# A change to a kernel

A Trainium2 kernel in raw Bass. Each change is traced through the code before it is run; then its result is given, and at the end why.

## The inputs

From the reference program:

~~~python
D_MODEL = 1024
BATCH = 1
SEQ = 256
DEPTH = 1
RET_HEADS = 4
RET_QK_DIM = 128
RET_V_DIM = 256
RET_CHUNK = 128
ROPE_BASE = 10000.0
MOBA_HEADS = 8
MOBA_HEAD_DIM = 128
MOBA_BLOCK = 256
MOBA_TOPK = 3
MOBA_Q_CHUNK = 16
D_FF = 2816
CONV_WIDTH = 3
NORM_EPS = 1e-6
RET_QK = RET_HEADS * RET_QK_DIM
RET_V = RET_HEADS * RET_V_DIM
MOBA_W = MOBA_HEADS * MOBA_HEAD_DIM
IN_SPLITS = (RET_QK, RET_QK, RET_V, RET_V, MOBA_W, MOBA_W, MOBA_W)
D_IN = RET_QK * 2 + RET_V * 2 + MOBA_W * 3
kernel_name = "hybrid_retention_moba_convffn"
_drawn_inputs = setup_inputs
def setup_inputs(seed: int = 0) -> dict:
    key = jax.random.key(seed)
    ks = jax.random.split(key, 18)
    f32 = jnp.float32
    def nrm(k, shape, fan_in):
        return jax.random.normal(k, shape, f32) * (fan_in ** -0.5)
    def gain(k, shape):
        return 1.0 + 0.02 * jax.random.normal(k, shape, f32)
    def small(k, shape):
        return 0.02 * jax.random.normal(k, shape, f32)
    L = DEPTH
    return {
        "x": jax.random.normal(ks[0], (BATCH, SEQ, D_MODEL), f32),
        "attn_norm": gain(ks[1], (L, D_MODEL)),
        "w_in": nrm(ks[2], (L, D_MODEL, D_IN), D_MODEL),
        "ret_norm_gain": gain(ks[3], (L, RET_V)),
        "ret_norm_bias": small(ks[4], (L, RET_V)),
        "moba_q_gain": gain(ks[5], (L, MOBA_HEAD_DIM)),
        "moba_k_gain": gain(ks[6], (L, MOBA_HEAD_DIM)),
        "w_ret_o": nrm(ks[7], (L, RET_V, D_MODEL), RET_V),
        "w_moba_o": nrm(ks[8], (L, MOBA_W, D_MODEL), MOBA_W),
        "w_gate": nrm(ks[9], (L, D_MODEL, 2 * D_MODEL), D_MODEL),
        "b_gate": small(ks[10], (L, 2 * D_MODEL)),
        "w_out": nrm(ks[11], (L, D_MODEL, D_MODEL), D_MODEL),
        "ffn_norm": gain(ks[12], (L, D_MODEL)),
        "w_up": nrm(ks[13], (L, D_MODEL, 2 * D_FF), D_MODEL),
        "conv_w": nrm(ks[14], (L, CONV_WIDTH, 2 * D_FF), CONV_WIDTH),
        "conv_b": small(ks[15], (L, 2 * D_FF)),
        "w_down": nrm(ks[16], (L, D_FF, D_MODEL), D_FF),
    }
def setup_inputs(seed=0):
    import zlib
    import numpy as np
    out = dict(_drawn_inputs(seed))
    spreads = {}
    factors = {'attn_norm': 3.532,
     'ret_norm_gain': 8.0,
     'ret_norm_bias': 8.0,
     'moba_q_gain': 8.0,
     'moba_k_gain': 8.0,
     'b_gate': 8.0,
     'ffn_norm': 12.365,
     'conv_b': 12.013}
    for name, (base, spread) in spreads.items():
        noise = np.random.default_rng([zlib.crc32(name.encode()), seed]).standard_normal(out[name].shape)
        drawn = base * np.exp(spread * noise) if base else spread * noise
        out[name] = __import__('jax').numpy.asarray(drawn.astype(out[name].dtype))
    for name, factor in factors.items():
        out[name] = (out[name] * factor).astype(out[name].dtype)
    return out
~~~

## The kernel

This version passes the check below. Parts that the changes do not touch are left out, as marked.

~~~python
import math
import numpy as np
import concourse.bass as bass
from concourse import mybir
from contextlib import ExitStack
P = 128
SEQ, D = 256, 1024
NT = SEQ // P
KT = D // P
RET_HEADS, RET_QK, RET_V = 4, 128, 256
MOBA_HEADS, HEAD = 8, 128
D_FF = 2816
EPS = 1e-6
BLOCK_COLS = 512
HALF_ELEMS = 2048
SLOTS = 4
SHIFT = 8
UP_COLS = 256
UP_BLOCKS = D_FF // UP_COLS
DOWN_HALVES = D_FF // P // 2
WARM_UP = 7
X_PIECES = ((0, 1), (1, 2), (2, 4), (4, 8))
HEAD_CUTS = ((0, 1, 2, 3, 4), (0, 1, 2, 3, 4), (0, 2, 4), (0, 2, 4))
QK_SCALE = 1.0 / math.sqrt(HEAD)
MASKED = -3.0e38
# ... lines 26 to 32 stand in the diff
UNITS = {}
for _name, _count in (("inv_row", 1), ("ret_scores", 4), ("ret_out", 4), ("scores0", 4), ("scores1", 4),
                      ("moba_out0", 2), ("moba_out1", 2), ("h2_t0", 2), ("h2_t1", 2),
                      ("up_chan", 2)):
    UNITS[_name] = (sum(c for _, c in UNITS.values()), _count)
def unit(name, j):
    return UNITS[name][0] + j
COL_Q_GAIN, COL_K_GAIN, COL_RET_GAIN, COL_RET_BIAS, COL_GATE_BIAS, COL_CONV = 0, 1, 2, 10, 18, 34
CONV_COLS = 16 * UP_BLOCKS
COLS = COL_CONV + CONV_COLS
def hybrid_layer(nc, x, x_chan0, x_chan1, x_chan2, x_chan3, weights, gain_row_in, cols, ident_in, mask_in, rotary_in, decay_in, out):
    f32 = mybir.dt.float32
    f32r = mybir.dt.float32r
    u16 = mybir.dt.uint16
# ... lines 47 to 50 left out
    with ExitStack() as ctx:
        def sb(name, shape, dt=f32):
            return ctx.enter_context(nc.sbuf_tensor(name, shape, dt))
        def sem(name):
            return ctx.enter_context(nc.semaphore(name))
        raw = [sb(f"w_raw{r}", [P, HALF_ELEMS]) for r in range(SLOTS)]
        inv_x = sb("inv_x", [P, 2])
        h_hi = sb("h_hi", [P, KT, SEQ], f32r)
        h_lo = sb("h_lo", [P, KT, SEQ], f32r)
# ... lines 60 to 78 left out
        area = sb("area", [P, 8192])
        x_head = sb("xs", [P, 2 * KT + 2048])
        w_pair = [w_pair0, w_pair1, w_pair2, w_pair3]
        xs, gain_col = x_head[:, 2 * KT:], x_head[:, 0:KT]
# ... lines 83 to 86 left out
        cos_t = area[:, 0:256]
        sin_t = area[:, 256:512]
        rotary = area[:, 0:512]
        decay = area[:, 512:2048]
        ret_t = area[:, 0:2048].rearrange("p (k s) -> p k s", k=KT)
        gates = area[:, 0:2048].rearrange("p (k s) -> p k s", k=KT)
        qr_t = area[:, 2048:3072].rearrange("p (h s) -> p h s", h=RET_HEADS)
        kr_t = area[:, 3072:4096].rearrange("p (h s) -> p h s", h=RET_HEADS)
        v_r = [part[:, KT:2 * KT, :].rearrange("p (t h) d -> p t h d", t=NT) for part in (a_hi, a_lo)]
        ret_p = [part[:, 0:6, :].rearrange("p k s -> p (k s)").rearrange("p (h s) -> p h s", h=RET_HEADS)
                 for part in (a_hi, a_lo)]
        qm_t = area[:, 2048:4096].rearrange("p (h s) -> p h s", h=MOBA_HEADS)
        km_t = area[:, 4096:6144].rearrange("p (h s) -> p h s", h=MOBA_HEADS)
        g_t = area[:, 6144:8192].rearrange("p (k s) -> p k s", k=KT)
        v_m = area[:, 6144:8192].rearrange("p (g t d) -> p g t d", g=2, t=NT)
        probs_t = area[:, 2048:5120].rearrange("p (h s) -> p h s", h=MOBA_HEADS)
        gain_row = area[:, 5120:6144]
        PAD = 2
        u_in = area[:, 0:2 * 4 * (PAD + SEQ)].rearrange("p (b m s) -> p b m s", b=2, m=4)
        conv = area[:, 2064:2064 + 2048].rearrange("p (b m s) -> p b m s", b=2, m=4)
# ... lines 107 to 110 left out
        prod = area[:, 6144:7168].rearrange("p (b m s) -> p b m s", b=2, m=2)
        x_tok = xs[:, :].rearrange("p (t d) -> p t d", t=NT)
        x_t = xs[:, :].rearrange("p (k s) -> p k s", k=KT)
        hn_t = area[:, 2048:4096].rearrange("p (k s) -> p k s", k=KT)
        y_tok = ys[:, :].rearrange("p (t d) -> p t d", t=NT)
        qn = xs[:, :].rearrange("p (b t d) -> p b t d", b=2, t=NT)
        ret_probs = xs[:, 0:1536].rearrange("p (h s) -> p h s", h=4)
        probs = [xs[:, 0:1536].rearrange("p (h s) -> p h s", h=4),
                 ys[:, 0:1536].rearrange("p (h s) -> p h s", h=4)]
        merged = ys[:, :].rearrange("p (k s) -> p k s", k=KT)
        ret_planes = [area[:, 1024 * t:1024 * t + 1024].bitcast(u16) for t in range(NT)]
        ret_turned = [area[:, 2048 + 1024 * t:3072 + 1024 * t].bitcast(u16) for t in range(NT)]
        PAIR = 2 * 3 * P
        pair_planes = [[area[:, 3584:3584 + PAIR], area[:, 5120:5120 + PAIR]], [xs[:, 0:PAIR], area[:, 5120:5120 + PAIR]]]
        pair_turned = [[area[:, 4352:4352 + PAIR], area[:, 2048:2048 + PAIR]],
                       [xs[:, PAIR:2 * PAIR], area[:, 3584:3584 + PAIR]]]
        planes = [part.bitcast(u16).rearrange("p (t w c) -> p t w c", t=NT, w=2)
# ... lines 128 to 133 stand in the diff
        head_loaded = {(n, q): raw_loaded[n] if q == cuts[-2] else sem(f"head_loaded{n}{q}")
                       for n, cuts in enumerate(HEAD_CUTS) for q in cuts[:-1]}
        x_chan_loaded = [sem(f"x_chan_loaded{c}") for c in range(len(X_PIECES))]
        xg_hi_ready = sem("xg_hi_ready")
        xg_lo_ready = sem("xg_lo_ready")
        hn_ready = sem("hn_ready")
        warm_done = sem("warm_done")
        hi_ready = sem("hi_ready")
        lo_ready = sem("lo_ready")
        piece_hi = sem("piece_hi")
        piece_lo = sem("piece_lo")
        half_used = sem("half_used")
        bank_read = [sem(f"bank_read{s}") for s in range(2)]
# ... lines 147 to 158 left out
        h_ready = sem("h_ready")
# ... lines 160 to 187 left out
        pads_ready = sem("pads_ready")
        up_tok_ready = sem("up_tok_ready")
        up_in_ready = sem("up_in_ready")
        conv_gate_done = sem("conv_gate_done")
        silu_done = sem("silu_done")
        prod_ready = sem("prod_ready")
        a_hi_ready = sem("a_hi_ready")
        a_split = sem("a_split")
        piece_summed = sem("piece_summed")
        last_columns_added = sem("last_columns_added")
        out_ready = sem("out_ready")
        stored = sem("stored")
        planes_ready = sem("planes_ready")
# ... lines 201 to 206 stand in the diff
        gains_ready = sem("gains_ready")
        dve_step = sem("dve_step")
        pool_step = sem("pool_step")
        def ubank(u):
            return bank[4 + u % 4]
        def wait_unit_read(eng, u):
            eng.wait_ge(unit_read[u % 4], u // 4 + 1)
        def wait_bank_read(eng, b, j):
            eng.wait_ge(bank_read[b % 2], 2 * (b // 2) + j + 1)
        def block_bank(b, j):
            return bank[2 * (b % 2) + j]
        def value_bank(b, t):
            return (bank[6 + t] if b == V_R0 else block_bank(b, t))[:, :]
        def w_parts(n, r=None):
            r = n % SLOTS if r is None else r
            if isinstance(n, int):
                moving = n // 2 in TOKEN_BLOCKS or n >= DOWN_FIRST_HALF + 2
# ... lines 224 to 229 left out
        def _(sp):
            def load_quarters(n, q0):
                q1 = q0 + HEAD_CUTS[n][1]
                part = weights[n, 32 * q0:32 * q1, :].rearrange("g (s c) -> (g s) c", c=512 * (q1 - q0))
                sp.dma_start(raw[n][:, 512 * q0:512 * q1], part).then_inc(head_loaded[n, q0], 16)
            def load_x_chan(c, piece):
                k0, k1 = X_PIECES[c]
                a, z = 2 * KT + SEQ * k0 if k0 else 0, 2 * KT + SEQ * k1
                sp.dma_start(x_head[:, a:z], piece).then_inc(x_chan_loaded[c], 16)
# ... lines 239 to 249 left out
            for q in (0, 2):
                for n in (2, 3):
                    load_quarters(n, q)
                if q == 0:
                    for t in range(NT):
                        sp.dma_start(y_tok[:, t, :], x_view[:, t, :]).then_inc(x_loaded[t], 16)
            sp.dma_start(ident[:, :], ident_in).then_inc(ident_loaded, 16)
            for r in range(SLOTS):
                sp.wait_ge(lo_ready, r + 1)
                sp.dma_start(raw[r][:, :], weights[SLOTS + r]).then_inc(raw_loaded[r], 16)
                if r == 0:
                    sp.dma_start(rotary, rotary_in).then_inc(rotary_loaded, 16)
                if r == SLOTS - 1:
                    sp.dma_start(decay, decay_in).then_inc(tables_loaded, 16)
                    sp.dma_start(mask[:, :], mask_in).then_inc(tables_loaded, 16)
                    sp.dma_start(col[:, :], cols).then_inc(tables_loaded, 16)
            def turn_heads(q):
                for t in range(NT):
                    sp.wait_ge(planes_ready, 2 * q + t + 1)
                    if q == 2:
                        sp.wait_ge(heads_turned[1][0], 16)
                        sp.wait_ge(heads_turned[1][1], 16)
                    sp.dma_start(turned[q][:, t].rearrange("p w h s -> p (w h) s"),
                                 planes[q][:, t].rearrange("p w c -> p (w c)"), transpose=True)\
                        .then_inc(heads_turned[q][t], 16)
            def turn_pairs(g):
                for j in range(2):
                    sp.wait_ge(pair_planes_ready, 2 * g + j + 1)
                    if g:
                        sp.wait_ge(pair_was_turned[0][0], 16)
                    sp.dma_start(pair_turned[g][j].bitcast(u16).rearrange("p (b s) -> p b s", s=P),
# ... lines 281 to 286 stand in the diff
                    sp.dma_start(ret_turned[t][:, 1024 * c:1024 * c + 1024].rearrange("p (b s) -> p b s", s=P),
# ... lines 288 to 298 stand in the diff
                    turn_heads(HEAD_TURNS[n])
                if n in (LAST_TURN - 2, LAST_TURN):
                    turn_pairs(1 - (LAST_TURN - n) // 2)
            with sp.Fori((LAST_TURN + 1) // SLOTS - 1, ROUNDS) as i:
                for r in range(SLOTS):
                    sp.wait_ge(lo_ready, i * SLOTS + (r + 1))
                    sp.dma_start(raw[r][:, :], weights[i * SLOTS + (r + SLOTS)]).then_inc(raw_loaded[r], 16)
            for n in range(SLOTS * (ROUNDS + 1), HALVES):
                sp.wait_ge(lo_ready, n - SLOTS + 1)
                sp.dma_start(raw[n % SLOTS][:, :], weights[n]).then_inc(raw_loaded[n % SLOTS], 16)
            for q, (t, c0, c1) in enumerate(OUT_PIECES):
                sp.wait_ge(out_ready, q + 1)
                sp.dma_start(out_view[:, t, c0:c1], y_tok[:, t, c0:c1]).then_inc(stored, 16)
            sp.wait_ge(stored, 16 * len(OUT_PIECES))
        @block.gpsimd
        def _(pool):
# ... lines 315 to 319 left out
            def inv_sqrt(dst, src, factor, width):
                step(nc.gpsimd.tensor_scalar(dst, src, factor, EPS, ALU.mult, ALU.add))
                return nc.gpsimd.tensor_tensor(dst, dst, neg_half[:, 0:width], ALU.pow)
            def split_words(q):
                for t in range(NT):
                    wait_bank_read(pool, Q_M0 + q, t)
                    if q == 1:
                        pool.wait_ge(ret_planes_ready, NT)
                    elif q == 2:
                        pool.wait_ge(heads_turned[0][0], 16)
                        pool.wait_ge(heads_turned[0][1], 16)
                    elif q == 3:
                        pool.wait_ge(heads_joined, 2)
                    nc.gpsimd.tensor_copy(planes[q][:, t], qn[:, q % 2, t].bitcast(u16).rearrange("p (c w) -> p w c", w=2))\
                        .then_inc(planes_ready, 1)
            nc.gpsimd.memset(w_parts(SLOTS - 1)[1][:, 0:P].bitcast(f32), 0.0).then_inc(zeros_ready, 1)
            step(nc.gpsimd.memset(neg_half[:, :], -0.5))
# ... lines 337 to 342 stand in the diff
                wait_unit_read(pool, unit("ret_out", RET_HEADS - 1))
                nc.gpsimd.tensor_copy(ret_planes[t].rearrange("p (w c) -> p w c", w=2),
                                      y_tok[:, t, :].bitcast(u16).rearrange("p (c w) -> p w c", w=2))\
                    .then_inc(ret_planes_ready, 1)
            split_ret(0)
            for q in range(4):
                pool.wait_ge(sums_qk, 2 * (q + 1))
                inv_sqrt(inv_qk[:, q, :], ss_qk[:, q, :], 1.0 / HEAD, 8).then_inc(inv_qk_ready, 1)
                if q == 0:
                    split_ret(1)
                split_words(q)
                if q == 0:
                    pool.wait_ge(tables_loaded, 48)
# ... lines 356 to 358 left out
            for g in range(2):
                for j in range(2):
# ... lines 361 to 365 left out
                    part = (ys if g else xs)[:, PAIR * j:PAIR * j + PAIR]
                    nc.gpsimd.tensor_copy(pair_planes[g][j].bitcast(u16).rearrange("p (w c) -> p w c", w=2),
                                          part.bitcast(u16).rearrange("p (c w) -> p w c", w=2))\
# ... lines 369 to 382 left out
        def _(pe):
# ... lines 384 to 392 left out
            def token_half(out_banks, n, tiles, first, last):
                hi, lo = (w.rearrange("p (k c) -> p k c", k=4) for w in w_parts(n))
                for kk, t in [(kk, t) for kk in range(4) for t in range(NT)]:
                    k = tiles[kk]
                    s_hi, s_lo = (part[:, k, P * t:P * t + P] for part in (h_hi, h_lo))
# ... lines 398 to 402 left out
            def value_products(k):
                for b in (V_R0, V_R1):
                    n, kk = 2 * (k // 4) + b, k % 4
                    hi, lo = (w[:, 512 * kk:512 * kk + 512] for w in w_parts(n))
                    if b == V_R0:
# ... lines 408 to 411 left out
                    if b == V_R0:
                        pe.wait_ge(xg_lo_ready, k + 1)
                    for t in range(NT):
                        mm(value_bank(b, t), xg_lo[:, k, P * t:P * t + P], hi, start=False, stop=False)
                    if kk < 3:
                        pe.wait_ge(piece_lo, 2 * (3 * (k // 4) + kk) + b + 1)
                    else:
                        pe.wait_ge(lo_ready, n + 1)
                    for t in range(NT):
                        ins = mm(value_bank(b, t), xg_hi[:, k, P * t:P * t + P], lo, start=False, stop=(k == KT - 1))
                    if kk == 3:
                        ins.then_inc(half_used, 1)
            def token_block(b):
# ... lines 425 to 430 stand in the diff
                        .then_inc(half_used, 1)
            def channel_half(banks, n, slot, r_hi, r_lo, h):
                hi, lo = (w.rearrange("p (k c) -> p k c", k=4) for w in w_parts(n, slot))
                for m in range(4):
                    o = banks[m // 2][:, SEQ * (m % 2):SEQ * (m % 2) + SEQ]
                    for kk in range(4):
                        k = 4 * h + kk
                        s_hi, s_lo = hi[:, kk, P * m:P * m + P], lo[:, kk, P * m:P * m + P]
                        mm(o, s_hi, r_hi[:, k, :], start=(k == 0 and m % 2 == 0), stop=False)
                        mm(o, s_hi, r_lo[:, k, :], start=False, stop=False)
                        ins = mm(o, s_lo, r_hi[:, k, :], start=False, stop=(k == KT - 1 and m % 2 == 1))
                return ins
            def channel_block(b, r_hi, r_lo, between=None):
# ... lines 444 to 451 stand in the diff
                        .then_inc(half_used, 1)
                    if h == 0 and between:
                        between()
            def transposes(name, j, pieces):
                o = start_unit(name, j)
                for c, piece in enumerate(pieces):
                    ins = nc.tensor.transpose(o[:, P * c:P * c + P], piece, ident[:, :])
                ins.then_inc(unit_made, 1)
            pe.wait_ge(zeros_ready, 1)
            zeros = w_parts(SLOTS - 1)[1][:, 0:P]
            zeros_4 = zeros.unsqueeze(1).broadcast_to([P, 4, P])
            def keep_warm(count):
                for _ in range(count):
# ... lines 465 to 475 left out
            def tail_ret_scores():
                for h in range(RET_HEADS):
                    if h == 0:
                        wait_bank_read(pe, V_R0, 1)
# ... lines 480 to 489 left out
            def tail_ret_out():
                wait_bank_read(pe, V_R0, 1)
                wait_bank_read(pe, V_R1, 1)
                for h in range(RET_HEADS):
                    pe.wait_ge(ret_p_split, h + 1)
                    o = start_unit("ret_out", h)
                    v0, v1 = ([part[:, t, h, :] for part in v_r] for t in range(NT))
                    p0, p1, p2 = ([part[:, h, P * c:P * c + P] for part in ret_p] for c in range(3))
# ... lines 498 to 510 left out
            def tail_moba_out(g):
                pe.wait_ge(pairs_joined, 2 * g + 2)
                if g == 0:
                    wait_bank_read(pe, V_M0, 1)
                    wait_bank_read(pe, V_M1, 1)
                for j in range(2):
                    o = start_unit(f"moba_out{g}", j)
                    for i in range(2):
                        h = 4 * g + 2 * j + i
                        v0, v1 = (v_m[:, g, t, HEAD * (h % 4):HEAD * (h % 4) + HEAD] for t in range(NT))
                        mm(o[:, SEQ * i:SEQ * i + SEQ], v0, probs_t[:, h, 0:SEQ], start=(i == 0), stop=False)
                        ins = mm(o[:, SEQ * i + P:SEQ * i + SEQ], v1, probs_t[:, h, SEQ:SEQ + P],
                                 start=False, stop=(i == 1))
                    ins.then_inc(unit_made, 1)
            for k in range(KT):
                value_products(k)
                if k == 6:
# ... lines 528 to 536 stand in the diff
            token_block(K_M0)
            token_block(K_M1)
            token_block(V_M0)
            token_block(V_M1)
            tail_scores(0)
            channel_block(GATE_R0, h_hi, h_lo)
            tail_scores(1)
            channel_block(GATE_R1, h_hi, h_lo)
            pe.wait_ge(ret_split, 4)
            channel_block(RET_O0, a_hi, a_lo)
            channel_block(RET_O1, a_hi, a_lo, lambda: tail_moba_out(0))
            channel_block(GATE_M0, h_hi, h_lo, lambda: tail_moba_out(1))
            channel_block(GATE_M1, h_hi, h_lo)
            wait_unit_read(pe, unit("moba_out1", 1))
            channel_block(MOBA_O0, a_hi[:, KT:2 * KT], a_lo[:, KT:2 * KT])
            channel_block(MOBA_O1, a_hi[:, KT:2 * KT], a_lo[:, KT:2 * KT])
            def one_tile(o, n, t, kh, first, last, after=None):
                hi, lo = (w.rearrange("p (k c) -> p k c", k=4) for w in w_parts(n))
                for kk in range(4):
                    k = 4 * kh + kk
                    s_hi, s_lo = (part[:, k, P * t:P * t + P] for part in (h_hi, h_lo))
# ... lines 558 to 570 left out
            for t in range(NT):
                for q in range(4):
                    n, kh, c = 2 * OUT0 + q, q // 2, q % 2
                    if t == 0:
                        pe.wait_ge(lo_ready, n + 1)
                        pe.wait_ge(merged_split, 2 * kh + 2)
                        if kh == 0:
                            wait_bank_free(OUT0 + c)
                    ins = one_tile(block_bank(OUT0 + c, t)[:, :], n, t, kh, kh == 0, kh == 1)
# ... lines 580 to 585 left out
            for t in range(NT):
                wait_bank_read(pe, OUT0, t)
                o = block_bank(UP0, t)
                for h in range(2):
                    n = 2 * UP0 + h
# ... lines 591 to 598 left out
            def up_half(b, n, free, slot, jj, h):
                pe.wait_ge(lo_ready, n + 1)
                if h == 0:
                    pe.wait_ge(bank_read[jj], free)
                channel_half([bank[2 * jj], bank[2 * jj + 1]], n, slot, h_hi, h_lo, h).then_inc(half_used, 1)
            up_transposes(0)
            for h in range(2):
                up_half(UP0 + 1, 2 * UP0 + 2 + h, UP0, 2 + h, 1, h)
                if h == 0:
                    up_transposes(1)
            with pe.Fori(1, UP_BLOCKS // 2) as i:
                for jj in range(2):
                    for h in range(2):
                        up_half(UP0, i * 4 + (2 * UP0 + 2 * jj + h), i * 2 + UP0, 2 * jj + h, jj, h)
            for h in range(2):
                up_half(UP0 + UP_BLOCKS - 1, DOWN_FIRST_HALF - 2 + h, UP0 + UP_BLOCKS - 1, h, 0, h)
            for j in range(DOWN_HALVES):
# ... lines 616 to 620 left out
                if last:
                    for t, first, end in OUT_PIECES:
# ... lines 623 to 625 left out
                        if alone:
                            pe.wait_ge(bank_read[0], UP0 + UP_BLOCKS + 1)
# ... lines 628 to 646 left out
        def _(act):
            A = nc.scalar.activation
            nc.scalar.preload_act_table(ACT.Square)
            def split(n, r=None, count=None):
# ... lines 651 to 654 left out
                A(w_parts(n, r)[0], raw[r][:, :], ACT.Copy).then_inc(hi_ready, 1)
            def split_quarter(n, q):
# ... lines 657 to 659 left out
                A(w_parts(n)[0][:, c], raw[n][:, c], ACT.Copy).then_inc(piece_hi, 1)
            def xg_high(k):
                A(xg_hi[:, k, :], x_t[:, k, :], ACT.Identity, scale=gain_col[:, k:k + 1]).then_inc(xg_hi_ready, 1)
            for c, (k0, k1) in enumerate(X_PIECES):
                act.wait_ge(x_chan_loaded[c], 16)
                for k in range(k0, k1):
                    xg_high(k)
                    for b in (V_R0, V_R1):
                        split_quarter(2 * (k // 4) + b, k % 4)
                    if k == 5:
                        for t, scratch in enumerate((square_out, square_out2)):
                            act.wait_ge(x_loaded[t], 16)
                            A(scratch, y_tok[:, t, :], ACT.Square, accum_out=ss_x[:, t:t + 1]).then_inc(sums_x[t], 1)
            def copy_block(b, dst):
                for t in range(NT):
                    act.wait_ge(half_used, 2 * b + 2)
                    A(dst(t), block_bank(b, t)[:, :], ACT.Copy).then_inc(bank_read[b % 2], 1)
            def ret_values_high(b):
                for t in range(NT):
                    act.wait_ge(half_used, b + 3)
                    act.wait_ge(inv_x_ready, t + 1)
                    h = 2 * (b - V_R0)
                    A(v_r[0][:, t, h:h + 2, :], value_bank(b, t).rearrange("p (h d) -> p h d", h=2), ACT.Identity,
                      scale=inv_x[:, t:t + 1]).then_inc(v_hi_ready, 1)
            def ret_probs_high():
                for h in range(RET_HEADS):
                    wait_unit_read(act, unit("ret_scores", h))
                    A(ret_p[0][:, h, :], ret_probs[:, h, :], ACT.Copy).then_inc(ret_p_hi_ready, 1)
            def h_high():
                for kh in range(2):
                    k = slice(4 * kh, 4 * kh + 4)
                    if kh == 0:
                        act.wait_ge(hn_ready, 1)
                    else:
                        wait_unit_read(act, unit("inv_row", 0))
                    A(h_hi[:, k, :], hn_t[:, k, :], ACT.Copy).then_inc(h_hi_ready, 1)
            def join_words(dst, turned):
                return A(dst.bitcast(u16).rearrange("p h (s w) -> p w h s", w=2), turned, ACT.Copy)
            def scale_keys(g):
                act.wait_ge(gains_ready, 1)
                for t in range(NT):
                    act.wait_ge(heads_joined, 2 * JOIN_ORDER.index(2 + g) + t + 1)
                    part = km_t[:, 4 * g:4 * g + 4, P * t:P * t + P]
# ... lines 703 to 712 stand in the diff
                    act.wait_ge(sums_qk, 2 * (b - Q_M0))
                for t in range(NT):
                    for h in range(4):
                        ins = A(discard[:, 4 * t + h, :], block_bank(b, t)[:, HEAD * h:HEAD * h + HEAD], ACT.Square,
                                accum_out=ss_qk[:, b - Q_M0, 4 * t + h:4 * t + h + 1])
                    ins.then_inc(sums_qk, 1)
            def sigmoid_gates(b, first, bias):
                act.wait_ge(half_used, 2 * b + 2)
                for j in range(2):
                    if first == GATE_M0:
                        wait_bank_read(act, RET_O1, 1)
                    for i in range(2):
                        k = 4 * (b - first) + 2 * j + i
                        c = COL_GATE_BIAS + bias + k
                        ins = A(gates[:, k, :], block_bank(b, j)[:, SEQ * i:SEQ * i + SEQ], ACT.Sigmoid,
                                bias=col[:, c:c + 1])
                    ins.then_inc(bank_read[b % 2], 1)
# ... lines 730 to 735 left out
            def ret_scale():
                act.wait_ge(ret_joined, NT)
                for k in range(KT):
                    ins = A(ret_t[:, k, :], ret_t[:, k, :], ACT.Identity,
# ... lines 740 to 743 left out
            def ret_high(g):
                for j in range(2 * g, 2 * g + 2):
                    act.wait_ge(ret_gated, j + 1)
                    A(a_hi[:, 2 * j:2 * j + 2, :], ret_t[:, 2 * j:2 * j + 2, :], ACT.Copy).then_inc(ret_hi_ready, 1)
            def exps(g):
                act.wait_ge(neg_max_ready, g + 1)
                for j in range(4):
                    for c, (lo_c, hi_c) in enumerate(((0, P), (P, P + SEQ))):
                        i = 8 * g + 2 * j + c
                        ins = A(probs[g][:, j, lo_c:hi_c], probs[g][:, j, lo_c:hi_c], ACT.Exp, scale=QK_SCALE,
                                bias=neg_max[:, i:i + 1], accum_out=row_sum[:, i:i + 1])
                ins.then_inc(exp_done, 1)
            def attn_read(g):
                for j in range(2):
# ... lines 758 to 760 left out
                    A(a_hi[:, k:k + 2, :], ubank(u)[:, :].rearrange("p (m s) -> p m s", m=2), ACT.Copy)\
                        .then_inc(attn_hi_ready, 1)
            def merged_high(b):
                for j in range(2):
                    i = 2 * (b - MOBA_O0) + j
                    act.wait_ge(merged_ready, i + 1)
                    A(h_hi[:, 2 * i:2 * i + 2, :], merged[:, 2 * i:2 * i + 2, :], ACT.Copy).then_inc(merged_hi_ready, 1)
            def square_x2(t, c):
                wait_bank_read(act, OUT0 + c, t)
                A(y_tok[:, t, 512 * c:512 * c + 512], x_tok[:, t, 512 * c:512 * c + 512], ACT.Square,
                  accum_out=ss_x2[:, 2 * t + c:2 * t + c + 1]).then_inc(sums_x2, 1)
            def h2_high(t):
                for kh in range(2):
                    u = unit(f"h2_t{t}", kh)
                    act.wait_ge(unit_made, u + 1)
                    A(h_hi[:, 4 * kh:4 * kh + 4, P * t:P * t + P],
                      ubank(u)[:, :].rearrange("p (k s) -> p k s", k=4), ACT.Copy).then_inc(h2_hi_ready, 1)
            def up_tok_read(t):
                if t == 0:
                    act.wait_ge(up_summed, 1)
                else:
                    act.wait_ge(half_used, 2 * UP0 + 2)
                A(y_tok[:, t, 0:512], block_bank(UP0, t)[:, :], ACT.Copy).then_inc(up_tok_ready, 1)
            first = {
                V_R1: lambda: (ret_values_high(V_R0), ret_values_high(V_R1)),
                G_R0: lambda: silu_gates(G_R0), G_R1: lambda: silu_gates(G_R1),
                Q_M0: lambda: square_heads(Q_M0),
                Q_M1: lambda: square_heads(Q_M1), K_M0: lambda: square_heads(K_M0),
                K_M1: lambda: square_heads(K_M1),
                V_M1: lambda: copy_block(V_M1, lambda t: v_m[:, 1, t, :]),
# ... lines 791 to 797 left out
            second = {
                V_R1: h_high, G_R0: ret_probs_high,
                V_M0: lambda: (ret_high(0), ret_high(1)), V_M1: lambda: (scale_keys(1), exps(0)),
                GATE_R0: lambda: sigmoid_gates(GATE_R0, GATE_R0, 0),
            }
            for b in range(OUT0):
# ... lines 804 to 810 left out
                if b == K_M0:
                    ret_join()
                if b == K_M1:
                    ret_scale()
                if b == V_M0:
                    copy_block(V_M0, lambda t: v_m[:, 0, t, :])
# ... lines 817 to 819 left out
            split(2 * UP0)
            split(2 * UP0 + 1)
# ... lines 822 to 824 left out
            split(2 * UP0 + 2)
            h2_high(1)
            up_tok_read(0)
            split(2 * UP0 + 3)
            up_tok_read(1)
            def up_read(jj, used, conv_before, read, conv_col):
# ... lines 831 to 833 left out
                for j in range(2):
                    A(u_in[:, jj, 2 * j:2 * j + 2, PAD:PAD + SEQ],
                      bank[2 * jj + j][:, :].rearrange("p (m s) -> p m s", m=2), ACT.Copy)
                    for i in range(2):
                        m = 2 * j + i
                        ins = A(conv[:, jj, m, :], bank[2 * jj + j][:, SEQ * i:SEQ * i + SEQ], ACT.Identity,
                                scale=conv_col(4 * m + 2), bias=conv_col(4 * m + 3))
                    ins.then_inc(bank_read[jj], 1)
                up_silu(jj, read)
            def up_silu(jj, read):
                act.wait_ge(conv_gate_done, read)
                A(conv[:, jj, 0:2, :], conv[:, jj, 0:2, :], ACT.Silu).then_inc(silu_done, 1)
            def up_high(jj, k, ready):
                act.wait_ge(prod_ready, ready)
                A(a_hi[:, k, :], prod[:, jj, :, :], ACT.Copy).then_inc(a_hi_ready, 1)
            def up_chan_read():
                for t in range(NT):
                    if t == 1:
                        split(2 * UP0 + 4)
                        split(2 * UP0 + 5)
                    u = unit("up_chan", t)
                    act.wait_ge(unit_made, u + 1)
                    A(u_in[:, 0, :, PAD + P * t:PAD + P * t + P], ubank(u)[:, :].rearrange("p (m s) -> p m s", m=4),
                      ACT.Copy).then_inc(up_in_ready, 1)
                act.wait_ge(up_in_ready, NT)
                for j in range(2):
                    for m in (2 * j, 2 * j + 1):
                        c = COL_CONV + 4 * m
                        ins = A(conv[:, 0, m, :], u_in[:, 0, m, PAD:PAD + SEQ], ACT.Identity,
                                scale=col[:, c + 2:c + 3], bias=col[:, c + 3:c + 4])
                    ins.then_inc(bank_read[0], 1)
                up_silu(0, 1)
            nc.scalar.preload_act_table(ACT.Silu)
            up_chan_read()
            up_high(0, slice(0, 2), 1)
            up_read(1, 2 * UP0 + 4, None, 2, lambda c: col[:, COL_CONV + 16 + c:COL_CONV + 16 + c + 1])
            split(2 * UP0 + 6)
            up_high(1, slice(2, 4), 2)
            split(2 * UP0 + 7)
            with act.Fori(1, UP_BLOCKS // 2) as i:
                for jj in range(2):
                    up_read(jj, i * 4 + (2 * UP0 + 2 * jj + 2), i * 2 + (jj - 1),
                            i * 2 + (jj + 1), lambda c: col[:, bass.ds(i * 32 + (COL_CONV + 16 * jj + c), 1)])
                    r = 2 * jj
                    split(i * 4 + (2 * UP0 + 4 + r), r, i * 16 + 16 * ((2 * UP0 + 4) // SLOTS + 1))
                    up_high(jj, bass.ds(i * 4 + 2 * jj, 2), i * 2 + (jj + 1))
                    r = 2 * jj + 1
                    split(i * 4 + (2 * UP0 + 4 + r), r, i * 16 + 16 * ((2 * UP0 + 4) // SLOTS + 1))
# ... lines 882 to 888 left out
        def _(dve):
# ... lines 890 to 927 left out
            def h_low():
                for kh in range(2):
                    k = slice(4 * kh, 4 * kh + 4)
                    dve.wait_ge(h_hi_ready, kh + 1)
                    tt(h_lo[:, k, :], hn_t[:, k, :], h_hi[:, k, :].bitcast(f32), ALU.subtract).then_inc(h_ready, 1)
                dve.wait_ge(h_ready, 2)
            for c, (k0, k1) in enumerate(X_PIECES):
                dve.wait_ge(x_chan_loaded[c], 16)
                for k in range(k0, k1):
                    xg_low(k)
                    for b in (V_R0, V_R1):
                        if (k, b) == (4, V_R1):
# ... lines 940 to 945 left out
            def rotate(b):
# ... lines 947 to 950 left out
                for j in range(2):
                    ps = block_bank(b, j)[:, :].rearrange("p (h s) -> p h s", h=2)
# ... lines 953 to 955 left out
                    tt(tmp[half:P], ps[0:half], spread(sin_t, 0, half), ALU.mult).then_inc(bank_read[b % 2], 1)
            def rotate_sums(b):
                for j in range(2):
                    wait_bank_read(dve, b, j)
                    dst = rotated(b)[:, 2 * j:2 * j + 2, :]
                    tt(dst, dst, sine_parts(j), ALU.add).then_inc(rot_ready, 1)
# ... lines 962 to 974 left out
            def ret_values_low(b):
                for t in range(NT):
                    dve.wait_ge(v_hi_ready, 2 * (b - V_R0) + t + 1)
                    h = 2 * (b - V_R0)
                    stt(out=v_r[1][:, t, h:h + 2, :], in0=value_bank(b, t).rearrange("p (h d) -> p h d", h=2),
                        scalar=inv_x[:, t:t + 1], in1=v_r[0][:, t, h:h + 2, :].bitcast(f32),
                        op0=ALU.mult, op1=ALU.subtract).then_inc(bank_read[b % 2], 1)
# ... lines 982 to 1001 left out
            def qk_norm(b):
                q = b - Q_M0
# ... lines 1004 to 1006 left out
                for t in range(NT):
                    tt(qn[:, q % 2, t].rearrange("p (h d) -> p h d", h=4),
                       block_bank(b, t)[:, :].rearrange("p (h d) -> p h d", h=4),
                       inv_qk[:, q, 4 * t:4 * t + 4].unsqueeze(2).broadcast_to([P, 4, HEAD]), ALU.mult)\
                        .then_inc(bank_read[b % 2], 1)
            def join_heads(q):
                if q:
                    dve.wait_ge(heads_joined, 2 * JOIN_ORDER.index(q))
                else:
                    dve.wait_ge(ret_joined, NT)
                for t in range(NT):
                    dve.wait_ge(heads_turned[q][t], 16)
                for t in range(NT):
# ... lines 1020 to 1026 stand in the diff
                    tt(ret_t[:, k, :], ret_t[:, k, :], g_t[:, k, :], ALU.mult).then_inc(ret_gated, 1)
            def ret_low(g):
                for j in range(2 * g, 2 * g + 2):
                    k = slice(2 * j, 2 * j + 2)
                    dve.wait_ge(ret_hi_ready, j + 1)
                    tt(a_lo[:, k, :], ret_t[:, k, :], a_hi[:, k, :].bitcast(f32), ALU.subtract).then_inc(ret_split, 1)
            def masked_max(g):
                if g == 0:
                    dve.wait_ge(planes_ready, 8)
                dve.wait_ge(heads_joined, 8)
                for j in range(4):
                    u = unit(f"scores{g}", j)
                    dve.wait_ge(unit_made, u + 1)
# ... lines 1040 to 1058 left out
            def join_pairs(g):
                for j in (1, 0):
# ... lines 1061 to 1063 left out
                    nc.vector.tensor_copy(
                        probs_t[:, 4 * g + 2 * j:4 * g + 2 * j + 2, :].bitcast(u16)
                        .rearrange("p h (s w) -> p w h s", w=2),
                        pair_turned[g][j].bitcast(u16).rearrange("p (w h s) -> p w h s", w=2, h=2))\
# ... lines 1068 to 1075 left out
            def gate_ret(b):
# ... lines 1077 to 1081 left out
                for j in range(2):
                    k = slice(4 * (b - RET_O0) + 2 * j, 4 * (b - RET_O0) + 2 * j + 2)
                    tt(merged[:, k, :], block_bank(b, j)[:, :].rearrange("p (m s) -> p m s", m=2), gates[:, k, :],
                       ALU.mult).then_inc(bank_read[b % 2], 1)
                wait_bank_read(dve, b, 1)
            def gate_moba(b):
# ... lines 1088 to 1094 left out
                def gated(j):
                    i, k = parts(j)
                    tt(gates[:, k, :], block_bank(b, j)[:, :].rearrange("p (m s) -> p m s", m=2), gates[:, k, :],
                       ALU.mult).then_inc(bank_read[b % 2], 1)
# ... lines 1099 to 1102 left out
                def low(j):
                    i, k = parts(j)
                    dve.wait_ge(merged_hi_ready, i + 1)
                    tt(h_lo[:, k, :], merged[:, k, :], h_hi[:, k, :].bitcast(f32), ALU.subtract)\
# ... lines 1107 to 1113 left out
            def residual(t, c):
                if t == 0:
                    dve.wait_ge(out_summed, c + 1)
                else:
                    dve.wait_ge(half_used, 2 * OUT0 + 3 + c)
                if (t, c) == (0, 0):
                    dve.wait_ge(x_again, 16)
                tt(x_tok[:, t, 512 * c:512 * c + 512], block_bank(OUT0 + c, t)[:, :],
                   x_tok[:, t, 512 * c:512 * c + 512], ALU.add).then_inc(bank_read[c], 1)
# ... lines 1123 to 1130 left out
            def h2_low(t):
                for kh in range(2):
                    u = unit(f"h2_t{t}", kh)
                    dve.wait_ge(h2_hi_ready, 2 * t + kh + 1)
                    part = (slice(None), slice(4 * kh, 4 * kh + 4), slice(P * t, P * t + P))
                    tt(h_lo[part], ubank(u)[:, :].rearrange("p (k s) -> p k s", k=4), h_hi[part].bitcast(f32),
                       ALU.subtract).then_inc(unit_read[u % 4], 1)
            first = {
                V_R1: lambda: (ret_values_low(V_R0), ret_values_low(V_R1)),
                Q_R: lambda: rotate(Q_R), K_R: lambda: (rotate(K_R), rotate_sums(K_R)),
                G_R0: decays, G_R1: group_stats,
                K_M1: lambda: join_heads(0), V_M0: lambda: (ret_gate(0), ret_gate(1)),
                V_M1: lambda: masked_max(0), GATE_R0: lambda: masked_max(1),
# ... lines 1144 to 1146 left out
            second = {
                V_R0: lambda: (scale_tables(), normalise()), V_R1: h_low,
                G_R0: ret_probs_low,
                G_R1: group_norm,
                Q_M0: lambda: qk_norm(Q_M0), Q_M1: lambda: qk_norm(Q_M1), K_M0: lambda: qk_norm(K_M0),
                K_M1: lambda: qk_norm(K_M1), V_M0: lambda: join_heads(2),
                V_M1: lambda: normalise_probs(0), GATE_R0: lambda: normalise_probs(1),
                RET_O0: lambda: gate_ret(RET_O0),
            }
            for b in range(OUT0):
                if b == MOBA_O1:
                    split(2 * b + 4)
                first.get(b, lambda: None)()
                if b != MOBA_O1:
                    split(2 * b + 4)
                second.get(b, lambda: None)()
# ... lines 1163 to 1168 stand in the diff
                    ret_low(1)
                    join_heads(1)
                if b == Q_R:
                    rotate_sums(Q_R)
            residual(0, 0)
            residual(0, 1)
            normalise2(0)
            split(2 * UP0)
            split(2 * UP0 + 1)
            residual(1, 0)
            h2_low(0)
            residual(1, 1)
            normalise2(1)
            h2_low(1)
            split(2 * UP0 + 2)
            split(2 * UP0 + 3)
# ... lines 1185 to 1187 left out
            def up_conv(jj, read, silu, conv_col, conv_steps):
                for j in range(2):
                    dve.wait_ge(bank_read[jj], read(j))
# ... lines 1191 to 1207 left out
            split(2 * UP0 + 4)
            split(2 * UP0 + 5)
            for b in range(2):
                up_conv(b, lambda j: UP0 + j + 1, b + 1,
                        lambda c: col[:, COL_CONV + 16 * b + c:COL_CONV + 16 * b + c + 1],
                        lambda s: steps0 + 3 * b + order[s])
                if b == 1:
                    split(2 * UP0 + 6)
                up_low(b, slice(2 * b, 2 * b + 2), b + 1)
            split(2 * UP0 + 7)
            with dve.Fori(1, UP_BLOCKS // 2) as i:
                for jj in range(2):
                    up_conv(jj, lambda j: i * 2 + (UP0 + j + 1), i * 2 + (jj + 1),
# ... lines 1221 to 1223 left out
                    split(i * 4 + (2 * UP0 + 4 + r), r)
                    up_low(jj, bass.ds(i * 4 + 2 * jj, 2), i * 2 + (jj + 1))
                    r = 2 * jj + 1
                    split(i * 4 + (2 * UP0 + 4 + r), r)
            b = UP_BLOCKS - 1
            up_conv(0, lambda j: UP0 + b + j + 1, b + 1,
# ... lines 1230 to 1281 left out
    return rotary, decay, mask, np.eye(P, dtype=np.float32)
# ... lines 1283 to 1311 left out
~~~

## The check

Each version is built for the chip and then run in the instruction-level simulator with its race detector on. The run must end, and the outputs must be finite and agree with the reference within bounds. A version can fail by a data race, a semaphore race, a deadlock, NaN or inf, wrong values, a read of memory that it has not written, or a refusal by the build. The simulator fills memory that was never written with NaN and refuses most reads of bytes that still belong to an earlier tile.

## Change 1, to the kernel above

~~~diff
--- before.py
+++ after.py
@@ -26,7 +26,7 @@
 (V_R0, V_R1, Q_R, K_R, G_R0, G_R1, Q_M0, Q_M1, K_M0, K_M1, V_M0, V_M1,
  GATE_R0, GATE_R1, RET_O0, RET_O1, GATE_M0, GATE_M1, MOBA_O0, MOBA_O1,
  OUT0, OUT1, UP0) = range(23)
-TOKEN_BLOCKS = (V_R0, V_R1, Q_M0, Q_M1, K_M0, K_M1, V_M0, V_M1, OUT0, OUT1, UP0)
+TOKEN_BLOCKS = (V_R0, V_R1, G_R0, G_R1, Q_M0, Q_M1, K_M0, K_M1, V_M0, V_M1, OUT0, OUT1, UP0)
 DOWN_FIRST_HALF = 2 * (UP0 + UP_BLOCKS)
 OUT_PIECES = ((0, 0, 512), (0, 512, 1024), (1, 0, 512), (1, 512, 768), (1, 768, 1024))
 HALVES = DOWN_FIRST_HALF + DOWN_HALVES
@@ -128,6 +128,11 @@
                   for part in (area[:, 4096:5120], ys[:, 0:1024], area[:, 4096:5120], area[:, 5120:6144])]
         turned = [part.bitcast(u16).rearrange("p (t w h s) -> p t w h s", t=NT, w=2, h=4)
                   for part in (area[:, 5120:6144], ys[:, 1024:2048], ys[:, 0:1024], xs[:, 0:1024])]
+        gate_tok = [area[:, 4096 + 1024 * q:5120 + 1024 * q].rearrange("p (t d) -> p t d", t=NT) for q in range(2)]
+        gate_planes = [area[:, 6144 + 1024 * q:7168 + 1024 * q].bitcast(u16).rearrange("p (t w c) -> p t w c", t=NT, w=2)
+                       for q in range(2)]
+        gate_turned = [part.bitcast(u16).rearrange("p (t w m s) -> p t w m s", t=NT, w=2, m=4)
+                       for part in (area[:, 2048:3072], xs[:, 1024:2048])]
         JOIN_ORDER = (0, 2, 3, 1)
         bank = [ctx.enter_context(nc.psum_tensor(f"bank{i}", [P, 512], f32)) for i in range(8)]
         raw_loaded = [sem(f"raw_loaded{r}") for r in range(SLOTS)]
@@ -201,6 +206,9 @@
         heads_turned = [[sem(f"heads_turned{q}{t}") for t in range(NT)] for q in range(4)]
         heads_joined = sem("heads_joined")
         keys_scaled = sem("keys_scaled")
+        gate_planes_ready = sem("gate_planes_ready")
+        gate_was_turned = [[sem(f"gate_was_turned{q}{t}") for t in range(NT)] for q in range(2)]
+        gates_joined = sem("gates_joined")
         ret_planes_ready = sem("ret_planes_ready")
         ret_turned_done = [sem(f"ret_turned_done{t}") for t in range(NT)]
         ret_joined = sem("ret_joined")
@@ -281,6 +289,12 @@
                                  pair_planes[g][j].bitcast(u16), transpose=True).then_inc(pair_was_turned[g][j], 16)
             LAST_TURN = 2 * GATE_R1 + 9
             ROUNDS = (HALVES - SLOTS) // SLOTS
+            def turn_gates(q):
+                for t in range(NT):
+                    sp.wait_ge(gate_planes_ready, 2 * q + t + 1)
+                    sp.dma_start(gate_turned[q][:, t].rearrange("p w m s -> p (w m) s"),
+                                 gate_planes[q][:, t].rearrange("p w c -> p (w c)"), transpose=True)\
+                        .then_inc(gate_was_turned[q][t], 16)
             def turn_ret(t):
                 sp.wait_ge(ret_planes_ready, t + 1)
                 for c in range(2):
@@ -288,11 +302,14 @@
                                  ret_planes[t][:, 1024 * c:1024 * c + 1024], transpose=True)\
                         .then_inc(ret_turned_done[t], 16)
             TURN_FIRST = 2 * Q_M0 + 9
+            GATE_TURNS = {2 * G_R0 + 8: 0, 2 * G_R1 + 8: 1}
             RET_TURNS = {TURN_FIRST: 0, TURN_FIRST + 1: 1}
             HEAD_TURNS = {TURN_FIRST + 2: 0, TURN_FIRST + 3: 1, TURN_FIRST + 4: 2, TURN_FIRST + 5: 3}
             for n in range(2 * SLOTS, LAST_TURN + 1):
                 sp.wait_ge(lo_ready, n - SLOTS + 1)
                 sp.dma_start(raw[n % SLOTS][:, :], weights[n]).then_inc(raw_loaded[n % SLOTS], 16)
+                if n in GATE_TURNS:
+                    turn_gates(GATE_TURNS[n])
                 if n in RET_TURNS:
                     turn_ret(RET_TURNS[n])
                 if n in HEAD_TURNS:
@@ -337,6 +354,12 @@
             for t in range(NT):
                 pool.wait_ge(sums_x[t], 1)
                 inv_sqrt(inv_x[:, t:t + 1], ss_x[:, t:t + 1], 1.0 / D, 1).then_inc(inv_x_ready, 1)
+            for q in range(2):
+                for t in range(NT):
+                    wait_bank_read(pool, G_R0 + q, t)
+                    nc.gpsimd.tensor_copy(gate_planes[q][:, t],
+                                          gate_tok[q][:, t].bitcast(u16).rearrange("p (c w) -> p w c", w=2))\
+                        .then_inc(gate_planes_ready, 1)
             pool.wait_ge(gn_stats_ready, 1)
             inv_sqrt(gn_rstd[:, :], gn_mv[:, :, 1], 1.0, 8).then_inc(gn_rstd_ready, 1)
             def split_ret(t):
@@ -425,6 +448,8 @@
                 for h in range(2):
                     n = 2 * b + h
                     pe.wait_ge(lo_ready, n + 1)
+                    if b == G_R0:
+                        pe.wait_ge(h_ready, h + 1)
                     if h == 0:
                         wait_bank_free(b)
                     token_half([block_bank(b, t) for t in range(NT)], n, range(4 * h, 4 * h + 4), h == 0, h == 1)\
@@ -444,8 +469,6 @@
                 for h in range(2):
                     n = 2 * b + h
                     pe.wait_ge(lo_ready, n + 1)
-                    if b == G_R0:
-                        pe.wait_ge(h_ready, h + 1)
                     if h == 0:
                         wait_bank_free(b)
                     channel_half([block_bank(b, 0), block_bank(b, 1)], n, n % SLOTS, r_hi, r_lo, h)\
@@ -528,9 +551,9 @@
                     inv_rows()
             channel_block(Q_R, xg_hi, xg_lo)
             channel_block(K_R, xg_hi, xg_lo)
-            channel_block(G_R0, h_hi, h_lo)
+            token_block(G_R0)
             tail_ret_scores()
-            channel_block(G_R1, h_hi, h_lo)
+            token_block(G_R1)
             tail_ret_out()
             token_block(Q_M0)
             token_block(Q_M1)
@@ -703,10 +726,8 @@
                     A(part, part, ACT.Identity, scale=col[:, COL_K_GAIN:COL_K_GAIN + 1]).then_inc(keys_scaled, 1)
             def silu_gates(b):
                 act.wait_ge(half_used, 2 * b + 2)
-                for j in range(2):
-                    k = 4 * (b - G_R0) + 2 * j
-                    A(g_t[:, k:k + 2, :], block_bank(b, j)[:, :].rearrange("p (m s) -> p m s", m=2), ACT.Silu)\
-                        .then_inc(bank_read[b % 2], 1)
+                for t in range(NT):
+                    A(gate_tok[b - G_R0][:, t], block_bank(b, t)[:, :], ACT.Silu).then_inc(bank_read[b % 2], 1)
             def square_heads(b):
                 act.wait_ge(half_used, 2 * b + 2)
                 if b > Q_M0:
@@ -1020,7 +1041,14 @@
                     dst = (qm_t if q < 2 else km_t)[:, 4 * (q % 2):4 * (q % 2) + 4, P * t:P * t + P]
                     nc.vector.tensor_copy(dst.bitcast(u16).rearrange("p h (s w) -> p w h s", w=2), turned[q][:, t])\
                         .then_inc(heads_joined, 1)
+            def join_gates(q):
+                for t in range(NT):
+                    dve.wait_ge(gate_was_turned[q][t], 16)
+                    dst = g_t[:, 4 * q:4 * q + 4, P * t:P * t + P]
+                    nc.vector.tensor_copy(dst.bitcast(u16).rearrange("p m (s w) -> p w m s", w=2), gate_turned[q][:, t])\
+                        .then_inc(gates_joined, 1)
             def ret_gate(g):
+                dve.wait_ge(gates_joined, 4)
                 for j in range(2 * g, 2 * g + 2):
                     dve.wait_ge(ret_affine, j + 1)
                     k = slice(2 * j, 2 * j + 2)
@@ -1163,6 +1191,9 @@
                 split(2 * b + 5)
                 if b in (GATE_R1, RET_O0):
                     join_pairs(b - GATE_R1)
+                if b == G_R1:
+                    join_gates(0)
+                    join_gates(1)
                 if b == V_M0:
                     join_heads(3)
                     ret_low(0)
~~~

### Trace

1. The hunks, in order.
 - `TOKEN_BLOCKS` gains G_R0 and G_R1 (4 and 5). Weight halves 8 to 11 change operand role.
 - New views. `gate_tok[q]` is area 4096+1024q, 1024 wide. `gate_planes[q]` is area 6144+1024q, 1024 wide. `gate_turned` is area 2048:3072 and xs 1024:2048.
 - New semaphores `gate_planes_ready`, `gate_was_turned[q][t]`, `gates_joined`.
 - SP: `turn_gates(q)` and `GATE_TURNS` = {16: 0, 18: 1}.
 - Pool: four word-splitting copies before `gn_stats_ready`.
 - PE: the `h_ready` wait moves from `channel_block` to `token_block`; G_R0 and G_R1 become token blocks.
 - ACT: `silu_gates` writes `gate_tok`, not `g_t`.
 - DVE: `join_gates` writes `g_t`; `ret_gate` waits `gates_joined` 4; both joins run at the end of b = 5.

2. PE. Does the moved wait still cover h? `pe.wait_ge(h_ready, h + 1)` stands before `token_half` with tiles 4h to 4h+3. `h_low` raises `h_ready` per half after `h_hi_ready`, so both parts of a half are written first. Bank counts are unchanged: two `bank_read` increments per block, now one per token tile. `wait_bank_read(pool, G_R0 + q, t)` matches: for G_R0, count 2·2+t+1 on `bank_read[0]`. The host packing of the weights is left out.

3. Can SP block for ever?
 - At n = 16 it has waited `lo_ready` 13, then waits `gate_planes_ready` 1 and 2. Those need ACT's SiLU of G_R0, which needs halves 8 and 9, loaded long before.
 - At n = 18 it waits `lo_ready` 15, reached by DVE's `split(14)` in b = 5. It then needs G_R1, whose halves 10 and 11 are also loaded.
 - DVE's `split(15)` precedes `join_gates`, and the load of half 15 was issued before n = 16.
 - Pool's copies precede the `gn_rstd` work, but they need only ACT's `silu_gates(G_R1)`, the `first` entry of b = 5. PE issues G_R1 before `tail_ret_out`.
 No cycle appears.

4. Does the turned data of q = 0 (area 2048:3072, also `qr_t`) land before `tail_ret_scores` has read the queries? That tail comes after `token_block(G_R0)` on PE, so `gate_planes_ready` alone gives no order. SP also waits `lo_ready` 13, raised by `split(12)`, which follows `decays` in b = 4's `first`. `decays` consumes the score units (its body is left out). The load gate orders it, if the body waits for all four units.

5. `gate_turned[1]` is xs 1024:2048, overlapping `ret_probs` at 1024:1536. SP's `lo_ready` 15 follows DVE's `ret_probs_low` of b = 4, which comes after ACT's `ret_p_hi_ready`. The later writer, `qk_norm(Q_M1)` into `qn`, is on DVE after `join_gates(1)`, behind its wait for `inv_qk_ready` 2, which Pool raises after it has waited on the `bank_read` increments of `qk_norm(Q_M0)`. The later `ret_turned` writes of 2048:4096 start at n = 21 behind `lo_ready` 18, raised by a b = 6 split after both joins. These reuses are ordered.

6. `gate_tok[0]` is the same area as `planes[0]`, and `gate_tok[1]` the same as `turned[0]`. Pool overwrites the first no earlier than in `split_words(0)`, later in its own stream and behind the `pool_step` wait of its `gn_rstd` work. SP writes the second only after it has waited `gate_planes_ready` 4, so Pool's reads are done. Older users of 4096:6144 in omitted lines cannot be checked.

7. Shapes: one `gate_planes[q][:, t]` is 2·512 u16 = 1024 per partition, eight 128-column blocks. `gate_turned[q][:, t]` is 2·4·128 = 1024. The join destination is 4 rows of 128 f32, or 4·256 u16. They agree, and the 2-byte DMA transpose runs from SP into SBUF, as the Trainium skill's DMA page requires. All transposes are on SP's one stream.

8. Now `g_t` against `gate_planes`. `g_t[:, 4q:4q+4]` is area 6144+1024q to 7168+1024q, exactly `gate_planes[q]`. The join therefore overwrites the source of the transposes. Is each source fully read by then?
 - For q = 0, `gate_planes[0][:, 0]` is 6144:6656 and `gate_planes[0][:, 1]` is 6656:7168.
 - Join t = 0 writes `g_t[:, 0:4, 0:128]`: columns 6144:6272, 6400:6528, 6656:6784 and 6912:7040. The last two lie inside the t = 1 source.
 - Before that write the loop executes only `dve.wait_ge(gate_was_turned[q][t], 16)` with t = 0. The wait for t = 1 comes after it.

9. Does another line order the t = 1 transpose before the t = 0 join? DVE's preceding waits in b = 5 concern the weight splits (`hi_ready`), the `ret_out` units, group statistics and `gn_rstd`; no printed one follows from completion of `gate_was_turned[0][1]`. SP's later issues do not prove completion either: SP never waits on `gate_was_turned`. The Trainium skill's DMA page says completion is not FIFO per issuing engine. Here even FIFO would not help, because the semaphore waited on belongs to the earlier transfer.

10. For q = 1 the window is tight. SP issues t = 0, waits `gate_planes_ready` 4 and issues t = 1 from 7680:8192. DVE, released by `gate_was_turned[1][0]`, writes 7680:7808 and 7936:8064 while that second transpose may be reading, or while Pool may still be writing that plane. By contrast, the printed `join_heads` has a full loop of both `heads_turned` waits before its copy loop.

11. The rest: `ret_gate` waits `gates_joined` 4, on which all four joins must have finished, so its reads of `g_t` are covered. `copy_block(V_M0)` writes the same area much later, its order against `ret_gate` not altered by this diff.

12. Weighing: deadlock and legality look sound, and the reuses of qr_t and xs are gated by the load loop. The unordered pair is DVE's t = 0 join writing `g_t` against SP's t = 1 transpose reading `gate_planes[q][:, 1]`, met first for q = 0 and again for q = 1. It exists on every schedule as a missing order, so the race detector should report it before any value comparison.

Verdict before the run: it fails with a data race (chance of passing: 7 in 100).

### Result

The version failed with a data race.

~~~text
RaceCondition: Single-core race (core 0)
WRITE(area) without proper synchronization with prior op READ(area) that updates gate_was_turned01 to 16, but this WRITE only waited on gate_was_turned01 >= 0. The prior op is SDMA packets on HWDGE queue of SP (qSPDynamicHW) engines 0,1,2,3,4,5,6,7,8,9,10,11,12,13,14,15 (#37 on engine 0).
Prior Instruction I-104 :  SP DmaTransposeAnt wait:S[gate_planes_ready]>=2 out=[dt.uint16@area_set+5120:[[16384, 128], [128, 8], [1, 128]]] in=[dt.uint16@area_set+13312:[[16384, 128], [1, 1024]]] tile_src_rows=16 tile_src_cols=128  update:S[gate_was_turned01]+=16
Current Instruction I-3717 : DVE TensorCopy wait:S[gate_was_turned00]>=16 out=[dt.uint16@area_set+12288:[[16384, 128], [1, 2], [512, 4], [2, 128]]] in=[dt.uint16@area_set+4096:[[16384, 128], [1, 1024]]]  update:S[gates_joined]++1
~~~

## Trying a fix

Step 8 found it: I-104 is SP's q = 0, t = 1 transpose, reading area from 6656 (u16 offset 13312). I-3717 is DVE's t = 0 join, which waited only gate_was_turned00. Both turns must finish before either copy; `join_gates` alone needs this, for both q.

~~~diff
--- before.py
+++ after.py
@@ -1045,4 +1045,5 @@
                 for t in range(NT):
                     dve.wait_ge(gate_was_turned[q][t], 16)
+                for t in range(NT):
                     dst = g_t[:, 4 * q:4 * q + 4, P * t:P * t + P]
                     nc.vector.tensor_copy(dst.bitcast(u16).rearrange("p m (s w) -> p w m s", w=2), gate_turned[q][:, t])\
~~~

With both waits ahead of both copies, each plane has been written by Pool and read by SP before `g_t` overwrites it, for q = 0 and q = 1. The added wait closes no cycle: SP issues both turns without needing the joins. What remains is a fault the first one hid, in the reuse of area or xs by left-out lines, or in the weight packing, which likely follows `TOKEN_BLOCKS`. Passing is likelier than not. Chance of passing: 82 in 100.

The patched version passed the check.

The pass confirms that waiting for both turns closes the race for both q, and that no hidden fault showed on the inputs run; the patched version was not run on a chip. The patch cures the fault and keeps the change whole. It gives up the overlap of the first copy with the second transpose, which was unsafe here. The forecast's remark on weight packing guessed at left-out lines, as its "likely" admits.

## Why change 1 failed

The rule: an engine's write over the source of a DMA must be ordered after that DMA's completion; in this kernel a wait on its completion semaphore, or on a signal that follows such a wait, gives that order. The need for it here comes from the layout, in which `g_t` and `gate_planes` share columns. Before the change `silu_gates` wrote `g_t` straight from PSUM and no DMA read that area there.

A chip lacks this order too: the Trainium skill's DMA page gives the completion semaphore as the ordering that an author has. If the copy lands first, turned gates would be wrong; how likely that is on a chip was not run.

The trace in hindsight. The forecast before the first run was right, by the real cause. Steps 8 and 9 decided it, and their columns recount correctly. `GATE_TURNS` keys 16 and 18, `lo_ready` 13, 15 and 18, and `gates_joined` 4 recount correctly too.

Step 10's "while Pool may still be writing that plane" is a guess: Pool's plane copies precede `gn_rstd_ready` in its stream, and step 9 itself counts `gn_rstd` among DVE's earlier waits, though the body of `group_norm` is left out. The patched version has no such exposure, since both transposes follow those copies.

Step 4 rested on the unseen body of `decays`, and step 6 left the older users of 4096:6144 open. The run of the patched version raises no objection there.

To carry over. Where a copy's destination shares memory with the source planes of several DMA transposes, check which planes each copy's strided rows touch, and that each copy is ordered after the completion of every transpose reading the planes it touches, for example by a direct wait or through a signal that follows one.
